# A change to a kernel

A Trainium2 kernel in raw Bass. Each change is traced through the code before it is run; then its result is given, and at the end why.

## The inputs

From the reference program:

~~~python
D_MODEL = 1024
BATCH = 1
SEQ = 256
DEPTH = 2
GRID_W = 64
CTX_LEN = 256
EPS = 1e-6
ROPE_BASE = 10000.0
QBLOCK = 128
N_MOD = 6
MLA_HEADS = 4
MLA_Q_RANK = 256
MLA_KV_RANK = 128
MLA_NOPE = 64
MLA_ROPE = 32
MLA_V = 64
MLA_SCALE = (MLA_NOPE + MLA_ROPE) ** -0.5
SWA_HEADS = 4
SWA_KV_HEADS = 2
SWA_HEAD_DIM = 64
SWA_WINDOW = 128
SWA_SCALE = SWA_HEAD_DIM ** -0.5
DIFF_HEADS = 4
DIFF_QK = 32
DIFF_V = 64
DIFF_SCALE = DIFF_QK ** -0.5
POOL_WINDOWS = (2, 4, 8, 16)
POOL_GROUP = 64
MIX_A = MLA_HEADS * MLA_V
MIX_B = SWA_HEADS * SWA_HEAD_DIM
MIX_C = DIFF_HEADS * DIFF_V
MIX_D = len(POOL_WINDOWS) * POOL_GROUP
D_MIX = MIX_A + MIX_B + MIX_C + MIX_D
IN_SIZES = (MLA_Q_RANK, MLA_KV_RANK, MLA_ROPE,
            SWA_HEADS * SWA_HEAD_DIM, SWA_KV_HEADS * SWA_HEAD_DIM, SWA_KV_HEADS * SWA_HEAD_DIM,
            2 * DIFF_HEADS * DIFF_QK, 2 * DIFF_HEADS * DIFF_QK, DIFF_HEADS * DIFF_V,
            MIX_D)
D_IN = sum(IN_SIZES)
N_EXPERT_GROUPS = 4
D_EXPERT = 512
def setup_inputs(seed: int = 0) -> dict:
    key = jax.random.key(seed)
    ks = jax.random.split(key, 24)
    f32 = jnp.float32
    def nrm(k, shape, scale):
        return jax.random.normal(k, shape, f32) * scale
    return {
        "x": nrm(ks[0], (BATCH, SEQ, D_MODEL), 1.0),
        "c": nrm(ks[1], (BATCH, D_MODEL), 1.0),
        "ctx": nrm(ks[2], (BATCH, CTX_LEN, D_MODEL), 1.0),
        "c_ctx": nrm(ks[3], (D_MODEL,), 1.0),
        "ada_w": nrm(ks[4], (DEPTH, D_MODEL, N_MOD * D_MODEL), 0.5 * D_MODEL ** -0.5),
        "ada_b": nrm(ks[5], (DEPTH, N_MOD * D_MODEL), 0.02),
        "norm_g": 1.0 + nrm(ks[6], (DEPTH, 4, D_MODEL), 0.05),
        "w_in": nrm(ks[7], (DEPTH, D_MODEL, D_IN), D_MODEL ** -0.5),
        "mla_q_gain": 1.0 + nrm(ks[8], (DEPTH, MLA_Q_RANK), 0.05),
        "mla_kv_gain": 1.0 + nrm(ks[9], (DEPTH, MLA_KV_RANK), 0.05),
        "mla_w_uq": nrm(ks[10], (DEPTH, MLA_Q_RANK, MLA_HEADS * (MLA_NOPE + MLA_ROPE)), MLA_Q_RANK ** -0.5),
        "mla_w_ukv": nrm(ks[11], (DEPTH, MLA_KV_RANK, MLA_HEADS * (MLA_NOPE + MLA_V)), MLA_KV_RANK ** -0.5),
        "swa_sink": nrm(ks[12], (DEPTH, SWA_HEADS), 0.5),
        "diff_lambda": nrm(ks[13], (DEPTH, 4, DIFF_QK), 0.1),
        "diff_subln": 1.0 + nrm(ks[14], (DEPTH, DIFF_V), 0.05),
        "pool_w": nrm(ks[15], (DEPTH, len(POOL_WINDOWS), POOL_GROUP, POOL_GROUP), POOL_GROUP ** -0.5),
        "pool_scale": 1.0 + nrm(ks[16], (DEPTH, MIX_D), 0.1),
        "w_out": nrm(ks[17], (DEPTH, D_MIX, D_MODEL), D_MIX ** -0.5),
        "router_gw": nrm(ks[18], (DEPTH, D_MODEL, N_EXPERT_GROUPS), D_MODEL ** -0.5),
        "router_gb": nrm(ks[19], (DEPTH, N_EXPERT_GROUPS), 0.01),
        "router_ew": nrm(ks[20], (DEPTH, D_MODEL, N_EXPERTS), D_MODEL ** -0.5),
        "router_eb": nrm(ks[21], (DEPTH, N_EXPERTS), 0.01),
        "exp_w_gu": nrm(ks[22], (DEPTH, N_EXPERTS, D_MODEL, 2 * D_EXPERT), D_MODEL ** -0.5),
        "exp_w_down": nrm(ks[23], (DEPTH, N_EXPERTS, D_EXPERT, D_MODEL), D_EXPERT ** -0.5),
    }
def setup_inputs(seed=0):
    import zlib
    import numpy as np
    out = dict(_drawn_inputs(seed))
    spreads = {}
    factors = {'mla_kv_gain': 8.0,
     'swa_sink': 64.0,
     'router_gb': 3.499,
     'diff_subln': 5.161,
     'router_eb': 5.585}
    for name, (base, spread) in spreads.items():
        noise = np.random.default_rng([zlib.crc32(name.encode()), seed]).standard_normal(out[name].shape)
        drawn = base * np.exp(spread * noise) if base else spread * noise
        out[name] = jnp.asarray(drawn.astype(out[name].dtype))
    for name, factor in factors.items():
        out[name] = (out[name] * factor).astype(out[name].dtype)
    return out
~~~

## The kernel

This version passes the check below. Parts that the changes do not touch are left out, as marked.

~~~python
import concourse.bass as bass
from concourse import mybir
from contextlib import ExitStack
import numpy as np
F32 = mybir.dt.float32
BF16 = mybir.dt.bfloat16
I32 = mybir.dt.int32
ALU = mybir.AluOpType
ACT = mybir.ActivationFunctionType
AX = mybir.AxisListType
ds = bass.ds
P = 128
D = 1024
KD = D // P
SEQ = 256
NTOK = 512
# ... lines 17 to 19 left out
HEADS = 4
# ... lines 21 to 27 left out
N_EXP, N_GRP, PER_GRP, F_EXP = 16, 4, 4, 512
BLK = 32
MORE = NTOK // BLK - 1
QUADS = P // BLK
MAXBLK = (2 * NTOK + N_EXP * (BLK - 1)) // BLK
COLS = MAXBLK + 3
LAM_INIT = [0.8 - 0.6 * float(np.exp(-0.3 * L)) for L in range(DEPTH)]
# ... lines 35 to 40 left out
def constants():
    cols, parts = 0, []
    def put(name, a):
        nonlocal cols
        full = np.zeros((P, a.shape[1]), np.float32)
        full[:a.shape[0]] = a
        CST[name] = (cols, cols + a.shape[1])
        cols += a.shape[1]
        parts.append(full)
# ... lines 50 to 86 left out
    put("earlier", np.tile((np.arange(4)[None, :] < np.arange(4)[:, None]).reshape(1, 16), (P, 1)))
    for layer, tiles in ((0, 4), (1, 2)):
        put(f"within{layer}", np.tile(np.arange(16 * tiles) % tiles > 0, (P, 1)))
    put("count", np.tile(np.arange(64), (P, 1)))
    put("quad", np.arange(P)[:, None] // BLK)
# ... lines 92 to 97 stand in the diff
    return np.concatenate(parts, 1)
CONSTANTS = constants()
class Marks:
    def __init__(self, nc, ctx, known):
        self.nc, self.ctx, self.known = nc, ctx, known
        self.sems, self.count, self.where, self.bank_of = {}, {}, {}, {}
    def sem(self, name):
        if name not in self.sems:
            self.sems[name] = self.ctx.enter_context(self.nc.semaphore(name))
        return self.sems[name]
    def mark(self, family, *keys, by=1):
        self.count[family] = self.count.get(family, 0) + by
        for key in keys:
            assert key not in self.where, key
            self.where[key] = (family, self.count[family])
        return self.sem(family), by
    def name(self, family, key):
        self.where[key] = (family, self.count[family])
    def at(self, *key):
        if self.known is None:
            return self.sem("unknown"), 1
        family, n = self.known.where[key]
        return self.sem(family), n
    def bank(self, *job):
        return (self.known or self).bank_of.get(job, 0)
def hybrid_block(nc, A, out, known=None):
    ctx = ExitStack()
    with ctx:
        M = Marks(nc, ctx, known)
        mark, at, sem = M.mark, M.at, M.sem
        def sb(name, shape, dt=F32):
            return ctx.enter_context(nc.sbuf_tensor(name, shape, dt))
# ... lines 130 to 134 left out
        ROW_GATE1, ROW_AMP2, ROW_GATE3, ROW_SHIFT2 = range(4)
        EXP_W = 12 * D
        W = [sb(f"weights{i}", [P, EXP_W]) for i in range(2)]
        stage = [W[i // 3][:, i % 3 * 4 * D:(i % 3 + 1) * 4 * D] for i in range(6)]
        x_tok = sb("x_tok", [P, 4, D])
# ... lines 140 to 144 left out
        def part(region, lo, n, s=None, **kw):
            a = region[:, lo:lo + n]
            return a.rearrange(s, **kw) if s else a
        PIECES = ("lo", "hi", "dn")
        pieces = [{name: part(W[i], n * 4 * D, 4 * D) for n, name in enumerate(PIECES)} for i in range(2)]
        pieces.append({"lo": hT[:, :, :].rearrange("p k t -> p (k t)"), "hi": R1[:, :], "dn": spare_w[:, :]})
        w_gu = [[w[name].rearrange("p (k c b j r) -> p k j c b r", k=4, c=2, b=4, j=QUADS) for name in PIECES[0:2]] for w in pieces]
        w_dn = [w["dn"].rearrange("p (k n) -> p k n", k=4) for w in pieces]
# ... lines 153 to 182 left out
        h_scaled = [part(R1, i * D, D) for i in range(2)]
        amp2_row, gate1_row = part(R1, 2 * D, D), part(R1, 3 * D, D)
        gate3_row = [part(W[0], s * D, D) for s in range(2)]
        ya = [part(R1 if i < 2 else spare_w, i % 2 * 2 * D, D) for i in range(4)]
        yb = [part(R1 if i < 2 else spare_w, (i % 2 * 2 + 1) * D, D) for i in range(4)]
        lat = sb("lat", [P, 4 * NTOK])
# ... lines 189 to 191 left out
        y_sb = [part(lat, i * 256, 256) for i in range(2)]
        silu_g, act_rows = (part(lat, 512 + i * P, P) for i in range(2))
        actT = part(lat, 768, P, "p (b s) -> p b s", b=4)
        xg = [part(lat, 896 + i * 256, 256) for i in range(2)]
        xgT = part(lat, 896 + 2 * 256, KD * BLK, "p (k s) -> p k s", k=KD)
# ... lines 197 to 205 left out
        shift2_row = part(spare_w, o, 2 * NTOK)
# ... lines 207 to 209 left out
        ones = sb("ones", [P, P])
        band = sb("band", [P, 2 * SEQ], BF16)
        ident16 = sb("ident16", [P, P], BF16)
        w_uq = sb("w_uq", [P, 2, 384])
# ... lines 214 to 237 left out
        st = sb("st", [P, 8, 8])
# ... lines 239 to 243 left out
        prefix = sb("prefix", [P, 64])
# ... lines 245 to 247 left out
        rs = sb("rs", [P, 40, 4])
# ... lines 249 to 252 left out
        spos_f = sb("spos_f", [P, 2, 8])
        chosen = sb("chosen", [P, 64])
        over, tied = (part(lat, i * 320, 320) for i in range(2))
        at_most, pos_of = part(lat, 640, 64), part(lat, 704, 2 * 64, "p (w c) -> p w c", w=2)
# ... lines 257 to 268 stand in the diff
        ident = C("ident")
        inv_count = C("inv_count").rearrange("p (j t) -> p j t", j=2)
# ... lines 271 to 282 left out
        def uses(place):
            return len(range(place, N_EXP, 3))
# ... lines 285 to 304 left out
        for L in range(DEPTH):
# ... lines 306 to 346 left out
        block = ctx.enter_context(nc.Block())
        @block.tensor
        def _(pe):
# ... lines 350 to 356 left out
            def take(*job, banks=RING):
                bank = min(banks, key=lambda x: taken.get(x, -1))
                reuse(bank, ("read",) + job)
                M.bank_of[job] = bank
                return psum[:, bank, :]
# ... lines 362 to 421 left out
                            tile(name, w, take(name, L), 0, SEQ).then_inc(*mark(S, ("filled", name, L)))
# ... lines 423 to 580 left out
                        nc.tensor.transpose(t[0:64, 0:P], row_src[:, :], ident).then_inc(*mark(S, ("filled", "rowT", L)))
# ... lines 582 to 665 left out
            def route(L):
# ... lines 667 to 670 left out
                nc.tensor.matmul(t[:, 0:n], C("before"), chosen[:, 0:n], start=True, stop=False)
# ... lines 672 to 680 left out
                mm.then_inc(*mark(S, ("filled", "s0", L)))
                pe.wait_ge(*at("slot_hot", L))
                t = take("st", L)
                for i in range(2 * nt):
                    for a in range(QUADS):
# ... lines 686 to 691 stand in the diff
                gu_ps, y_ps = psum[:, 1, :], psum[:, 3, :]
                x_ready, act_ready, actT_ready = sem(f"x_ready{L}"), sem(f"act_ready{L}"), sem(f"actT_ready{L}")
                gu_done, y_done, y_copied = sem(f"gu_done{L}"), sem(f"y_done{L}"), sem(f"y_copied{L}")
                def gate_up(g, place, landed=None):
                    pe.wait_ge(act_ready, g + 1)
                    pe.sem_inc(sem("pe_hold"), 1)
                    pe.wait_ge(x_ready, g + 1)
                    for k in range(KD):
                        w = w_gu[place][k // 4]
                        if landed is not None and k % 4 == 0:
                            pe.wait_ge(sem(f"w_{('lo', 'hi')[k // 4]}{place}"), landed)
                            pe.sem_inc(sem("pe_hold"), 1)
                        for j in range(QUADS):
                            mm = nc.tensor.matmul(gu_ps[BLK * j:BLK * j + BLK, 0:256], xgT[:, k, :], w[:, k % 4, j, :, :, :],
                                                  start=(k == 0), stop=(k == KD - 1), skip_group_check=True)
                        if k == KD // 2 - 1:
                            mm.then_inc(sem(f"lo_done{L}"), 1)
                    mm.then_inc(gu_done, 1)
                def down(g, place):
                    pe.wait_ge(y_copied, g + 1)
                    pe.sem_inc(sem("pe_hold"), 1)
                    pe.wait_ge(actT_ready, g + 1)
                    for b in range(4):
                        for j in range(QUADS):
                            mm = nc.tensor.matmul(y_ps[BLK * j:BLK * j + BLK, 0:256], actT[:, b, :], w_dn[place][:, b, j * 256:(j + 1) * 256],
                                                  start=(b == 0), stop=(b == 3), skip_group_check=True)
                    mm.then_inc(y_done, 1)
                pe.wait_ge(*at("tab", L))
                def expert(triple, place, first=False):
                    before = L * uses(place)
                    n_blocks = pe.value_load(tabs[L][0:1, ds(triple * 3 + (T_NB + place), 1)], min_val=1, max_val=MORE + 1)
                    start = pe.value_load(tabs[L][0:1, ds(triple * 3 + (T_START + place), 1)], min_val=0, max_val=MAXBLK)
                    landed = (triple + (before + 1)) * 16
                    gate_up(start, place, landed)
                    if not first:
                        down(start - 1, (place + 2) % 3)
                    pe.wait_ge(sem(f"w_dn{place}"), landed)
                    pe.sem_inc(sem("pe_hold"), 1)
                    with pe.If(n_blocks > 1):
                        with pe.Fori(start + 1, start + n_blocks) as g:
                            gate_up(g, place)
                            down(g - 1, place)
# ... lines 734 to 773 left out
            pe.wait_ge(*at("ones"))
            for L in range(DEPTH):
                if L:
                    pe.wait_ge(*at("banks_out", L - 1))
                    turn_combined("pe_comb", L, 0)
                project(L)
# ... lines 780 to 787 stand in the diff
                for at_col, lo, hi in ((0, 0, MLA_NOPE), (2 * P, MLA_NOPE, MLA_QK)):
                    dst = w_uq[:, j, at_col:at_col + HEADS * (hi - lo)].rearrange("p (h c) -> p h c", h=HEADS)
                    eng.dma_start(dst, src[:, :, lo:hi]).then_inc(*mark(S, by=16))
# ... lines 791 to 798 left out
        def read(eng, *job):
            eng.wait_ge(*at("filled", *job))
            return psum[:, M.bank(*job), :]
        @block.scalar
        def _(act):
# ... lines 804 to 856 left out
                    act.wait_ge(*at("h_tile", 0, 3))
# ... lines 858 to 863 left out
                    keys = [("read", "kr", L), ("tile", L, "kr")] if g == 3 else []
# ... lines 865 to 876 left out
                        .then_inc(*mark(S, ("read", f"bq{j}", L), ("tile", L, f"bq{j}")))
# ... lines 878 to 907 left out
                a(qr[:, 0:SEQ], src[:, 0:SEQ], ACT.Copy, scale=MLA_SCALE).then_inc(*mark(S, ("read", "qr", L), ("tile", L, "qr")))
# ... lines 909 to 1010 left out
            def route(L):
                S, nt = f"act_route{L}", tiles(L)
                act.wait_ge(*at("g_shift", L))
                a(r4[:, 1, 0:nt, :], r4[:, 0, 0:nt, :], ACT.Exp).then_inc(*mark(S, ("g_exp", L)))
                act.wait_ge(*at("top_diff", L))
                a(rs[:, 7, 0:nt], rs[:, 6, 0:nt], ACT.Exp).then_inc(*mark(S, ("top_exp", L)))
            def experts(L):
                gu_done, silu_ready = sem(f"gu_done{L}"), sem(f"silu_ready{L}")
                y_done, y_copied = sem(f"y_done{L}"), sem(f"y_copied{L}")
                def silu(g):
                    act.wait_ge(gu_done, g + 1)
                    a(silu_g, psum[:, 1, 0:P], ACT.Silu).then_inc(silu_ready, 1)
                def y_out(n, par):
                    act.wait_ge(y_done, n)
                    act.wait_ge(sem(f"y_stored{par}{L}"), ((n + 1) >> 1) * (16 * QUADS))
                    a(y_sb[par], psum[:, 3, 0:256], ACT.Copy).then_inc(y_copied, 1)
                    act.wait_ge(y_copied, n + 1)
                    for j in range(QUADS):
                        act.dma_start(y_rows[ds(n * BLK - BLK, BLK), j * 256:(j + 1) * 256], y_sb[par][BLK * j:BLK * j + BLK, :])\
                            .then_inc(sem(f"y_stored{par}{L}"), 16)
# ... lines 1031 to 1035 left out
                total = act.value_load(tabs[L][0:1, T_TOTAL:T_TOTAL + 1], min_val=N_EXP, max_val=MAXBLK)
# ... lines 1037 to 1039 left out
                with act.Fori(1, (total + 1) >> 1) as pair:
                    for par in range(2):
                        g = pair * 2 + par
                        silu(g)
                        y_out(g, 1 - par)
# ... lines 1045 to 1055 stand in the diff
                    a(rs[:, 22, tt:tt + 1], rs[:, 21, tt:tt + 1], ACT.Exp, scale=-0.5).then_inc(*mark(S, ("y_rstd", L, tt)))
                for s in range(nt // 2):
# ... lines 1058 to 1104 left out
            for L in range(DEPTH):
# ... lines 1106 to 1111 left out
                    a(dlp[:, :, :, 0:1].rearrange("p a b c -> p (a b c)"), dls[:, :], ACT.Exp).then_inc(*mark("act_lam", ("lam_exp",)))
                mix(L)
# ... lines 1114 to 1120 stand in the diff
        def _(v):
            tt_, ts, stt = nc.vector.tensor_tensor, nc.vector.tensor_scalar, nc.vector.scalar_tensor_tensor
# ... lines 1123 to 1288 left out
            def diff_norm(L, q):
# ... lines 1290 to 1294 left out
                tt_(o_, o_, subln[:, L, :].unsqueeze(1).to_broadcast([P, HEADS, 64]), ALU.mult).then_inc(*mark(S, ("om", L, "diff", q)))
            def add_out(L):
                S, n = f"v_out{L}", tiles(L)
                def update(tt):
                    v.wait_ge(*at("gate1_row", L, tt // 2))
# ... lines 1300 to 1305 stand in the diff
                        stt(t, read(v, "ot", L, tt, half), rs[:, 17, tt:tt + 1], gate1_row[:, c], ALU.mult, ALU.mult)\
                            .then_inc(*mark(S, ("read", "ot", L, tt, half)))
                        v.wait_ge(*at("read", "ot", L, tt, half))
                        tt_(x_tok[:, tt, c], x_tok[:, tt, c], t, ALU.add).then_inc(*mark(S, ("x", L, 1, tt, half)))
                def evict(tt):
                    src = read(v, "xt", L, tt, 1).rearrange("p (k t) -> p k t", k=4)
                    nc.vector.tensor_copy(hT[:, 4:8, tt * P:(tt + 1) * P], src).then_inc(*mark(S, ("read", "xt", L, tt, 1), ("xT", L, tt, 1)))
                def scale(tt):
# ... lines 1314 to 1320 stand in the diff
                    v.wait_ge(*at(("x2", L, tt), "rstd"))
                    dst = lg[:, 0:20 * n].rearrange("p (g t j) -> p g t j", g=5, t=n)[:, :, tt, :]
                    stt(dst, read(v, "lg", L, tt)[:, 0:20].rearrange("p (g j) -> p g j", g=5), rs[:, 36, tt:tt + 1],
# ... lines 1324 to 1334 left out
            def x_turn(L, par):
                nc.vector.transpose(xgT[:, :, :].rearrange("p k s -> p (k s)"), xg[par]).then_inc(sem(f"x_ready{L}"), 1)
            def route(L):
                S, nt = f"v_route{L}", q_tokens(L) // P
                n = [0]
                def step(ins, *keys):
                    n[0] += 1
                    ins.then_inc(*mark(S, ("step", L, n[0]), *keys))
                    v.wait_ge(*at("step", L, n[0]))
# ... lines 1344 to 1357 left out
                step(ts(gpick[:, 0:4 * nt].rearrange("p (g t) -> p t g", t=nt), rank[:, 0:4 * nt].rearrange("p (t g) -> p t g", t=nt), 0.0, None, ALU.is_equal))
                step(tt_(chosen[:, 0:ne].rearrange("p (g j t) -> p g t j", g=4, t=nt), at_most[:, 0:ne].rearrange("p (g t j) -> p g t j", g=4, t=nt),
# ... lines 1360 to 1405 stand in the diff
                step(red(s1(0), g_, AX.X, ALU.max))
                step(tt_(r4[:, 0, 0:nt, :], g_, s1(0).unsqueeze(2).to_broadcast([P, nt, 4]), ALU.subtract), ("g_shift", L))
# ... lines 1408 to 1417 left out
                step(ts(s1(5), s1(7), 1.0, None, ALU.add))
# ... lines 1419 to 1424 stand in the diff
                def block(g, par):
                    v.wait_ge(sem(f"gathered{1 - par}{L}"), ((g + 1) >> 1) * 16 + 16)
                    v.sem_inc(sem("v_hold"), 1)
                    v.wait_ge(gu_done, g + 1)
                    x_turn(L, 1 - par)
                    v.wait_ge(silu_ready, g + 1)
                    tt_(act_rows, silu_g, psum[:, 1, P:2 * P], ALU.mult).then_inc(act_ready, 1)
                    if not isinstance(g, int) or g:
                        v.wait_ge(y_done, g)
                        v.sem_inc(sem("v_hold"), 1)
                    v.wait_ge(act_ready, g + 2)
                    nc.vector.transpose(actT[:, :, :].rearrange("p b s -> p (b s)"), act_rows).then_inc(actT_ready, 1)
                    v.wait_ge(actT_ready, g + 1)
                total = v.value_load(tabs[L][0:1, T_TOTAL:T_TOTAL + 1], min_val=N_EXP, max_val=MAXBLK)
# ... lines 1439 to 1507 left out
            nc.vector.tensor_copy(ada_bT[:, :], t[:, P:P + 96]).then_inc(*mark(S0, ("read", "vec")))
# ... lines 1509 to 1518 left out
            for L in range(DEPTH):
# ... lines 1520 to 1524 left out
                    shared_rows()
# ... lines 1526 to 1533 stand in the diff
            def zero_queries(L):
# ... lines 1535 to 1553 left out
                def step(ins, *keys):
                    n[0] += 1
                    ins.then_inc(*mark(S, ("pstep", L, j, n[0]), *keys))
                    g_.wait_ge(*at("pstep", L, j, n[0]))
# ... lines 1558 to 1585 left out
                    g_.wait_ge(*at("filled", "lg", L - 1, tiles(L - 1) - 1))
# ... lines 1587 to 1593 left out
            def vector_row(L, which, s, dst, key):
                src = vec_out[L].rearrange("(j k) p -> j (k p)", k=KD)[2 * which + s]
                g_.dma_start(dst, src.partition_broadcast(P)).then_inc(*mark(f"dma_{key}{s}", (key, L, s), by=16))
            def route(L):
# ... lines 1598 to 1604 left out
                for tt in range(nt):
                    g_.wait_ge(*at("h_scaled", L, tt))
# ... lines 1607 to 1612 stand in the diff
                    dst = h_out.rearrange("p (a k r) -> p k a r", a=QUADS, k=KD)
                    gt(dst, h_scaled[tt % 2].rearrange("p (k a r) -> p k a r", k=KD, a=QUADS),
                       shift2_row.rearrange("p (k a r) -> p k a r", k=KD, a=QUADS), ALU.add).then_inc(*mark(S, ("h_tile", L, tt)))
                    g_.wait_ge(*at("h_tile", L, tt))
# ... lines 1617 to 1622 stand in the diff
                for tt in range(tiles(L)):
                    g_.wait_ge(*at("h_stored", L, tt))
                g_.wait_ge(*at("slot0", L))
                def gather(g, par, made=False):
                    if made:
                        g_.sem_inc(col_ready, 1)
# ... lines 1629 to 1631 left out
                        g_.sem_inc(sem("hold"), 1)
# ... lines 1633 to 1643 left out
                        g_.sem_inc(sem("hold"), 1)
# ... lines 1645 to 1648 left out
                g_.sem_inc(sem("hold"), 1)
# ... lines 1650 to 1653 left out
                g_.sem_inc(sem("hold"), 1)
# ... lines 1655 to 1671 left out
            for L in range(DEPTH):
                zero_queries(L)
                cosines(L)
                pooling(L, 0)
# ... lines 1676 to 1682 stand in the diff
                it = items[n]
                buf = buffers[n]
                if buf in buffers[:n] and it not in [("in", 1, i) for i in range(3)]:
                    last = max(i for i in range(n) if buffers[i] == buf)
                    sp.wait_ge(*at("used", last))
                dst = staged(it) if it[0] != "ada" else stage[buf].rearrange("p (k c) -> p k c", k=2)
# ... lines 1689 to 1701 left out
            for L in range(DEPTH):
# ... lines 1703 to 1705 left out
                    sp.wait_ge(sem(f"{DONE['lo']}{L - 1}"), cum)
# ... lines 1707 to 1734 left out
                sp.wait_ge(*at("filled", "pool", L, 1))
                load_piece(L, 0, 0, "dn")
                for n in (hi - 2, hi - 1):
                    sp.wait_ge(*at("used", n))
                for piece in (("lo", "dn") if L else ("lo", "hi")):
# ... lines 1740 to 1748 stand in the diff
                def next_expert(triple, place):
                    cum = sp.value_load(tabs[L][0:1, ds(triple * 3 + (T_CUM - 3 + place), 1)], min_val=1, max_val=MAXBLK)
                    for piece, done in DONE.items():
                        sp.wait_ge(sem(f"{done}{L}"), cum)
# ... lines 1753 to 1782 left out
~~~

## The check

Each version is built for the chip and then run in the instruction-level simulator with its race detector on. The run must end, and the outputs must be finite and agree with the reference within bounds. A version can fail by a data race, a semaphore race, a deadlock, NaN or inf, wrong values, a read of memory that it has not written, or a refusal by the build. The simulator fills memory that was never written with NaN and refuses most reads of bytes that still belong to an earlier tile.

## Change 1, to the kernel above

~~~diff
--- before.py
+++ after.py
@@ -92,6 +92,7 @@
     for layer, tiles in ((0, 4), (1, 2)):
         put(f"token{layer}", QUADS * np.tile(np.arange(P)[:, None] + P * np.arange(tiles)[None], (1, 2)))
     put("quarter", np.arange(P)[:, None] // DIFF_QK == np.arange(4)[None])
+    put("tokens", np.tile(QUADS * np.arange(SEQ), (P, 1)))
     put("quarter_scaled", (np.arange(P)[:, None] // DIFF_QK == np.arange(4)[None]) * DIFF_SCALE)
     CST["loaded"] = (0, cols)
     put("zeros", np.zeros((P, D // 2)))
@@ -257,12 +258,21 @@
         place_hot = part(lat, 0, 8 * BLK, "p (i s) -> p i s", i=8)
         hot0 = part(lat, 2 * NTOK, 4 * BLK, "p (t s) -> p t s", t=4)
         block_id = part(lat, 3 * NTOK, 8 * COLS, "p (i b) -> p i b", i=8)
+        h_last = [x_tok[:, 2 + tt, :] for tt in range(2)]
+        place_last, place_token, place_weight, hot_parts = (part(lat, o, 4 * BLK, "p (i s) -> p i s", i=4) for o in (896, 1664, 1792, 1920))
+        block_last = part(lat, 1152, 4 * COLS, "p (i b) -> p i b", i=4)
+        hot = part(lat, 1024, 2 * BLK, "p (t s) -> p t s", t=2)
+        assert 1152 + 4 * COLS <= 896 + 2 * 256
+        uq = w_uq[:, :, :].rearrange("p j n -> p (j n)")
+        hot_weight, slot_now = uq[:, 0:SEQ], uq[:, SEQ:SEQ + 2]
+        slot_table = uq[:, 2 * SEQ:2 * SEQ + 2 * COLS].rearrange("p (b w) -> p b w", w=2)
         slots = sb("slots", [P, COLS], I32)
         slot_col = sb("slot_col", [P, 2], I32)
         tabs = [sb(f"tab{L}", [P, 64], I32) for L in range(DEPTH)]
         T_NB, T_START, T_CUM, T_TOTAL = 0, 16, 32, 48
         psum = ctx.enter_context(nc.psum_tensor("psum", [P, 8, 512], F32))
         RING, B_SUM, B_ADA = range(6), 6, 7
+        B_ROWS, B_GU, B_TABLE, B_Y, B_OUT = 0, 1, 2, 3, range(4, 8)
         def C(name, rows_=P):
             a, b = CST[name]
             return cst[0:rows_, a:b]
@@ -686,6 +696,112 @@
                         mm = nc.tensor.matmul(t[BLK * a:BLK * a + BLK, 0:COLS], place_hot[:, i, :], block_id[:, i, :],
                                               start=(i == 0), stop=(i == 2 * nt - 1), skip_group_check=True)
                 mm.then_inc(*mark(S, ("filled", "st", L)))
+            def select(g):
+                pe.wait_ge(sem("hot_ready"), g + 1)
+                if not isinstance(g, int):
+                    pe.sem_inc(sem("pe_hold"), 1)
+                for tt in range(2):
+                    moving = h_last[tt].rearrange("p (k a r) -> p a k r", k=KD, a=QUADS)
+                    for a in range(QUADS):
+                        mm = nc.tensor.matmul(psum[BLK * a:BLK * a + BLK, B_ROWS, 0:256], hot[:, tt, :], moving[:, a, :, :],
+                                              start=(tt == 0), stop=(tt == 1), skip_group_check=True)
+                mm.then_inc(sem("selected"), 1)
+            def route_last():
+                L, S, nt = 1, "pe_route1", 2
+                pe.wait_ge(*at("hot_zero"))
+                for bank in (B_ROWS, B_GU, B_Y, *B_OUT):
+                    if bank in last_read:
+                        pe.wait_ge(*at(*last_read[bank]))
+                for bank in B_OUT:
+                    nc.tensor.matmul(psum[:, bank, :], hot_weight[:, 0:P], x_tok[:, 0, 0:512], start=True, stop=True, skip_group_check=True)
+                pe.wait_ge(*at("chosen", L))
+                t = take("rk", L, banks=(B_TABLE,))
+                n = 16 * nt
+                nc.tensor.matmul(t[:, 0:n], C("before"), chosen[:, 0:n], start=True, stop=False)
+                nc.tensor.matmul(t[:, 0:n], ones[:, :], prefix[:, 0:n], start=False, stop=True)
+                nc.tensor.matmul(t[:, n:n + 16], ones[:, :], prefix[:, 0:n].rearrange("p (e t) -> p e t", t=nt)[:, :, nt - 1], start=True, stop=True)\
+                    .then_inc(*mark(S, ("filled", "rk", L)))
+                for tt in range(nt):
+                    pe.wait_ge(*at("h_tile", L, tt))
+                select(0)
+            def slot_tables():
+                L, S = 1, "pe_route1"
+                for job, key, places_ in ((("st", L), ("slot_hot", L), place_token), (("wt", L), ("place_weight", L), place_weight)):
+                    pe.wait_ge(*at(*key))
+                    t = take(*job, banks=(B_TABLE,))
+                    for i in range(4):
+                        for a in range(QUADS):
+                            mm = nc.tensor.matmul(t[BLK * a:BLK * a + BLK, 0:COLS], places_[:, i, :], block_last[:, i, :],
+                                                  start=(i == 0), stop=(i == 3), skip_group_check=True)
+                    mm.then_inc(*mark(S, ("filled", *job)))
+            def experts_last():
+                L = 1
+                gu_ps, y_ps = psum[:, B_GU, :], psum[:, B_Y, :]
+                x_ready, act_ready, actT_ready = sem(f"x_ready{L}"), sem(f"act_ready{L}"), sem(f"actT_ready{L}")
+                gu_done, y_done, y_copied = sem(f"gu_done{L}"), sem(f"y_done{L}"), sem(f"y_copied{L}")
+                def gate_up(g, place, landed=None):
+                    pe.wait_ge(act_ready, g + 1)
+                    pe.sem_inc(sem("pe_hold"), 1)
+                    pe.wait_ge(x_ready, g + 1)
+                    for k in range(KD):
+                        w = w_gu[place][k // 4]
+                        if landed is not None and k % 4 == 0:
+                            pe.wait_ge(sem(f"w_{('lo', 'hi')[k // 4]}{place}"), landed)
+                            pe.sem_inc(sem("pe_hold"), 1)
+                        for j in range(QUADS):
+                            mm = nc.tensor.matmul(gu_ps[BLK * j:BLK * j + BLK, 0:256], xgT[:, k, :], w[:, k % 4, j, :, :, :],
+                                                  start=(k == 0), stop=(k == KD - 1), skip_group_check=True)
+                        if k == KD // 2 - 1:
+                            mm.then_inc(sem(f"lo_done{L}"), 1)
+                    mm.then_inc(gu_done, 1)
+                def down(done, place):
+                    pe.wait_ge(y_copied, done)
+                    pe.sem_inc(sem("pe_hold"), 1)
+                    pe.wait_ge(actT_ready, done)
+                    for b in range(4):
+                        for j in range(QUADS):
+                            mm = nc.tensor.matmul(y_ps[BLK * j:BLK * j + BLK, 0:256], actT[:, b, :], w_dn[place][:, b, j * 256:(j + 1) * 256],
+                                                  start=(b == 0), stop=(b == 3), skip_group_check=True)
+                    mm.then_inc(y_done, 1)
+                def add_rows(count):
+                    pe.wait_ge(sem("hot_weighted"), count)
+                    pe.sem_inc(sem("pe_hold"), 1)
+                    pe.wait_ge(y_copied, count)
+                    for tt in range(2):
+                        for j in range(QUADS):
+                            mm = nc.tensor.matmul(psum[:, B_OUT[j], tt * 256:(tt + 1) * 256], hot_weight[BLK * j:BLK * j + BLK, tt * P:(tt + 1) * P],
+                                                  y_sb[0][BLK * j:BLK * j + BLK, :], start=False, stop=True, skip_group_check=True)
+                    mm.then_inc(sem("rows_added"), 1)
+                def block(g, place, place_before, landed=None):
+                    gate_up(g, place, landed)
+                    select(g + 1)
+                    down(g, place_before)
+                    add_rows(g)
+                gate_up(0, 0, (uses(0) + 1) * 16)
+                select(1)
+                slot_tables()
+                pe.wait_ge(*at("tab", L))
+                def expert(triple, place, first=False):
+                    n_blocks = pe.value_load(tabs[L][0:1, ds(triple * 3 + (T_NB + place), 1)], min_val=1, max_val=MORE + 1)
+                    start = pe.value_load(tabs[L][0:1, ds(triple * 3 + (T_START + place), 1)], min_val=0, max_val=MAXBLK)
+                    landed = (triple + (uses(place) + 1)) * 16
+                    if not first:
+                        block(start, place, (place + 2) % 3, landed)
+                    pe.wait_ge(sem(f"w_dn{place}"), landed)
+                    pe.sem_inc(sem("pe_hold"), 1)
+                    with pe.If(n_blocks > 1):
+                        with pe.Fori(start + 1, start + n_blocks) as g:
+                            block(g, place, place)
+                for place in range(3):
+                    expert(0, place, first=(place == 0))
+                with pe.Fori(1, N_EXP // 3) as triple:
+                    for place in range(3):
+                        expert(triple, place)
+                expert(N_EXP // 3, 0)
+                total = pe.value_load(tabs[L][0:1, T_TOTAL:T_TOTAL + 1], min_val=N_EXP, max_val=MAXBLK)
+                down(total, 0)
+                add_rows(total)
+                add_rows(total + 1)
             def experts(L):
                 for bank in (1, 3):
                     pe.wait_ge(*at(*last_read[bank]))
@@ -780,8 +896,12 @@
                 latent_projections(L)
                 mix(L)
                 project_out(L)
-                route(L)
-                experts(L)
+                if L == 0:
+                    route(L)
+                    experts(L)
+                else:
+                    route_last()
+                    experts_last()
         def small_weights(eng, L, S):
             for j in range(2):
                 src = A["mla_w_uq"][L].rearrange("(j p) (h c) -> p j h c", p=P, h=HEADS)[:, j, :, :]
@@ -1045,11 +1165,37 @@
                 with act.If((total & 1) < 1):
                     y_out(total, 1)
                 act.sem_inc(sem("hold_act"), 1)
+            def experts_last():
+                L = 1
+                gu_done, silu_ready = sem(f"gu_done{L}"), sem(f"silu_ready{L}")
+                y_done, y_copied = sem(f"y_done{L}"), sem(f"y_copied{L}")
+                def silu(g):
+                    act.wait_ge(gu_done, g + 1)
+                    a(silu_g, psum[:, B_GU, 0:P], ACT.Silu).then_inc(silu_ready, 1)
+                def y_out(n):
+                    act.wait_ge(y_done, n)
+                    act.wait_ge(sem("rows_added"), n)
+                    a(y_sb[0], psum[:, B_Y, 0:256], ACT.Copy).then_inc(y_copied, 1)
+                act.wait_ge(*at("tab", L))
+                act.sem_inc(y_copied, 1)
+                total = act.value_load(tabs[L][0:1, T_TOTAL:T_TOTAL + 1], min_val=N_EXP, max_val=MAXBLK)
+                silu(0)
+                with act.Fori(1, total) as g:
+                    silu(g)
+                    y_out(g)
+                y_out(total)
+                act.wait_ge(sem("rows_added"), total + 1)
+                act.sem_inc(sem("hold_act"), 1)
             def combine(L):
                 S, nt = f"act_comb{L}", tiles(L)
                 def y_stats(tt):
-                    act.wait_ge(*at("y_sum", L, tt))
-                    a(yb[tt], ya[tt], ACT.Square, accum_out=rs[:, 20, tt:tt + 1]).then_inc(*mark(S, ("y_sq", L, tt)))
+                    if L:
+                        src = psum[:, 4:8, tt * 256:(tt + 1) * 256]
+                        ins = a(yb[tt].rearrange("p (j c) -> p j c", j=4), src, ACT.Square, accum_out=rs[:, 20, tt:tt + 1])
+                    else:
+                        act.wait_ge(*at("y_sum", L, tt))
+                        ins = a(yb[tt], ya[tt], ACT.Square, accum_out=rs[:, 20, tt:tt + 1])
+                    ins.then_inc(*mark(S, ("y_sq", L, tt)))
                     act.wait_ge(*at("y_sq", L, tt))
                     a(rs[:, 21, tt:tt + 1], rs[:, 20, tt:tt + 1], ACT.Ln, scale=1.0 / D, bias=C("eps")).then_inc(*mark(S, ("y_ln", L, tt)))
                     act.wait_ge(*at("y_ln", L, tt))
@@ -1114,7 +1260,10 @@
                 project_out(L)
                 route(L)
                 act.preload_act_table(ACT.Silu)
-                experts(L)
+                if L == 0:
+                    experts(L)
+                else:
+                    experts_last()
                 act.preload_act_table_set(LN_EXP)
                 combine(L)
         @block.vector
@@ -1300,6 +1449,9 @@
                     v.wait_ge(*at(("o", L, tt), "rstd"))
                     if tt >= 2:
                         v.wait_ge(*at("h_tile", L, tt - 2))
+                    if L and tt == 0:
+                        v.wait_ge(*at("filled", "qn", L, 1))
+                        nc.vector.memset(hot_weight, 0.0).then_inc(*mark(S, ("hot_zero",)))
                     for half in range(2):
                         c = slice(half * 512, half * 512 + 512)
                         t = h_scaled[tt % 2][:, c]
@@ -1314,7 +1466,7 @@
                     v.wait_ge(*at("amp2_row", L, tt // 2))
                     v.wait_ge(*at(("x2", L, tt), "rstd"))
                     v.wait_ge(*at("x", L, 1, tt, 1))
-                    stt(h_scaled[tt % 2], x_tok[:, tt, :], rs[:, 36, tt:tt + 1], amp2_row, ALU.mult, ALU.mult)\
+                    stt(h_last[tt] if L else h_scaled[tt % 2], x_tok[:, tt, :], rs[:, 36, tt:tt + 1], amp2_row, ALU.mult, ALU.mult)\
                         .then_inc(*mark(S, ("h_scaled", L, tt)))
                 def logits(tt):
                     v.wait_ge(*at("read", "rt_c", L))
@@ -1360,46 +1512,61 @@
                          gpick[:, 0:4 * nt].rearrange("p (g t) -> p g t", t=nt).unsqueeze(3).to_broadcast([P, 4, nt, 4]), ALU.mult))
                 step(nc.vector.tensor_tensor_scan(prefix[:, 0:ne], C(f"within{L}"), chosen[:, 0:ne], 0.0, ALU.mult, ALU.add),
                      ("chosen", L))
-                tt_(rs[:, 38, 0:nt], C(f"token{L}")[:, 0:nt], chosen[:, 0:nt], ALU.mult).then_inc(*mark(S, ("token0", L)))
+                if L == 0:
+                    tt_(rs[:, 38, 0:nt], C(f"token{L}")[:, 0:nt], chosen[:, 0:nt], ALU.mult).then_inc(*mark(S, ("token0", L)))
                 for which in range(2):
                     ts(at_most[:, 0:ne], rank[:, 4 * nt:20 * nt], float(which), None, ALU.is_equal).then_inc(*mark(S, ("ranked", L, which)))
                     v.wait_ge(*at("ranked", L, which))
                     step(tt_(picked[:, which, 0:ne].rearrange("p (t g j) -> p g t j", g=4, t=nt), at_most[:, 0:ne].rearrange("p (g t j) -> p g t j", g=4, t=nt),
                              gpick[:, 0:4 * nt].rearrange("p (g t) -> p g t", t=nt).unsqueeze(3).to_broadcast([P, 4, nt, 4]), ALU.mult))
                 t = read(v, "rk", L)
-                step(tt_(hot0[:, 0:nt, :], t[:, 0:nt].unsqueeze(2).to_broadcast([P, nt, BLK]),
+                first_hot, value = (hot0, rs[:, 38, 0:nt]) if L == 0 else (hot, chosen[:, 0:nt])
+                step(tt_(first_hot[:, 0:nt, :], t[:, 0:nt].unsqueeze(2).to_broadcast([P, nt, BLK]),
                          C("count")[:, 0:BLK].unsqueeze(1).to_broadcast([P, nt, BLK]), ALU.is_equal))
-                v.wait_ge(*at("token0", L))
-                step(tt_(hot0[:, 0:nt, :], hot0[:, 0:nt, :], rs[:, 38, 0:nt].unsqueeze(2).to_broadcast([P, nt, BLK]), ALU.mult), ("hot0", L))
+                if L == 0:
+                    v.wait_ge(*at("token0", L))
+                step(tt_(first_hot[:, 0:nt, :], first_hot[:, 0:nt, :], value.unsqueeze(2).to_broadcast([P, nt, BLK]), ALU.mult), ("hot0", L))
+                if L:
+                    v.sem_inc(sem("hot_ready"), 1)
+                    v.sem_inc(sem(f"act_ready{L}"), 1)
+                    v.sem_inc(sem("hot_weighted"), 1)
                 step(ts(cnt_i[:, 0, :], t[:, ne:ne + 16], float(BLK - 1), None, ALU.add))
                 step(ts(cnt_i[:, 1, :], cnt_i[:, 0, :], -BLK, None, ALU.bitwise_and))
                 step(ts(nb32[:, 1:17], cnt_i[:, 1, :], float(BLK), None, ALU.max))
                 step(nc.vector.tensor_tensor_scan(start32[:, :], ones[:, 0:17], nb32[:, :], 0.0, ALU.mult, ALU.add))
-                first = read(v, "s0", L)
-                ts(slot_col[:, 0:1], first[:, 0:1], C("quad"), None, ALU.add).then_inc(*mark(S, ("read", "s0", L), ("slot0", L)))
+                if L == 0:
+                    first = read(v, "s0", L)
+                    ts(slot_col[:, 0:1], first[:, 0:1], C("quad"), None, ALU.add).then_inc(*mark(S, ("read", "s0", L), ("slot0", L)))
+                else:
+                    rows_turn(1)
                 place = vals[:, 0, 0:ne].rearrange("p (t e) -> p t e", t=nt)
                 step(tt_(place, t[:, 0:ne].rearrange("p (e t) -> p t e", t=nt), start32[:, 0:16].unsqueeze(1).to_broadcast([P, nt, 16]), ALU.add), ("read", "rk", L))
                 step(tt_(pos_of[:, :, 0:ne], picked[:, :, 0:ne], vals[:, 0, 0:ne].unsqueeze(1).to_broadcast([P, 2, ne]), ALU.mult))
                 step(red(rs[:, 11:13, 0:nt], pos_of[:, :, 0:ne].rearrange("p w (t e) -> p w t e", t=nt), AX.X, ALU.add))
                 step(nc.vector.tensor_copy(spos[:, 0:2 * nt].rearrange("p (w t) -> p w t", w=2), rs[:, 11:13, 0:nt]), ("spos", L))
                 n2 = 2 * nt
+                in_block, in_token, blocks = (place_hot, place_hot, block_id) if L == 0 else (place_last, place_token, block_last)
                 ts(spos_t[:, 0, 0:n2], spos[:, 0:n2], BLK - 1, None, ALU.bitwise_and)
                 step(ts(spos_t[:, 1, 0:n2], spos[:, 0:n2], 5, None, ALU.logical_shift_right))
                 step(nc.vector.tensor_copy(spos_f[:, :, 0:n2], spos_t[:, :, 0:n2]))
-                tt_(place_hot[:, 0:n2, :], spos_f[:, 0, 0:n2].unsqueeze(2).to_broadcast([P, n2, BLK]),
+                tt_(in_block[:, 0:n2, :], spos_f[:, 0, 0:n2].unsqueeze(2).to_broadcast([P, n2, BLK]),
                     C("count")[:, 0:BLK].unsqueeze(1).to_broadcast([P, n2, BLK]), ALU.is_equal).then_inc(*mark(S, ("place_hot", L)))
-                tt_(block_id[:, 0:n2, :], spos_f[:, 1, 0:n2].unsqueeze(2).to_broadcast([P, n2, COLS]),
+                tt_(blocks[:, 0:n2, :], spos_f[:, 1, 0:n2].unsqueeze(2).to_broadcast([P, n2, COLS]),
                     C("count")[:, 0:COLS].unsqueeze(1).to_broadcast([P, n2, COLS]), ALU.is_equal).then_inc(*mark(S, ("block_id", L)))
                 v.wait_ge(*at("place_hot", L))
-                tt_(place_hot[:, 0:n2, :], place_hot[:, 0:n2, :], C(f"token{L}").unsqueeze(2).to_broadcast([P, n2, BLK]), ALU.mult)\
+                tt_(in_token[:, 0:n2, :], in_block[:, 0:n2, :], C(f"token{L}").unsqueeze(2).to_broadcast([P, n2, BLK]), ALU.mult)\
                     .then_inc(*mark(S, ("slot_hot", L)))
+                if L:
+                    v.wait_ge(*at("block_id", L))
+                    hot_rows(1)
                 for off, src in ((T_NB, nb32[:, 1:17]), (T_START, start32[:, 0:16]), (T_CUM, start32[:, 1:17]), (T_TOTAL, start32[:, 16:17])):
                     ins = ts(tabs[L][:, off:off + src.shape[1]], src, 1.0 / BLK, None, ALU.mult)
                 step(ins, ("tab", L))
-                t = read(v, "st", L)
-                ts(slots[:, :], t[:, 0:COLS], C("quad"), None, ALU.add).then_inc(*mark(S, ("read", "st", L), ("slots", L)))
-                v.wait_ge(sem(f"gathered0{L}"), 16)
-                x_turn(L, 0)
+                if L == 0:
+                    t = read(v, "st", L)
+                    ts(slots[:, :], t[:, 0:COLS], C("quad"), None, ALU.add).then_inc(*mark(S, ("read", "st", L), ("slots", L)))
+                    v.wait_ge(sem(f"gathered0{L}"), 16)
+                    x_turn(L, 0)
                 def s1(i):
                     return rs[:, i, 0:nt]
                 g_ = lg[:, 0:4 * nt].rearrange("p (t g) -> p t g", t=nt)
@@ -1419,6 +1586,60 @@
                 step(nc.vector.reciprocal(s1(8), s1(5)))
                 step(tt_(s1(9), s1(8), s1(4), ALU.mult))
                 step(tt_(s1(10), s1(9), s1(7), ALU.mult), ("weights", L))
+                if L:
+                    step(tt_(place_weight.rearrange("p (w t) s -> p w t s", w=2), place_last.rearrange("p (w t) s -> p w t s", w=2),
+                             rs[:, 9:11, 0:nt].unsqueeze(3).to_broadcast([P, 2, nt, BLK]), ALU.mult), ("place_weight", L))
+                    for which, job in enumerate(("st", "wt")):
+                        nc.vector.tensor_copy(slot_table[:, :, which], read(v, job, L)[:, 0:COLS]).then_inc(*mark(S, ("read", job, L)))
+            def rows_turn(count):
+                v.wait_ge(sem("selected"), count)
+                if not isinstance(count, int):
+                    v.sem_inc(sem("v_hold"), 1)
+                nc.vector.transpose(xgT[:, :, :].rearrange("p k s -> p (k s)"), psum[:, B_ROWS, 0:256]).then_inc(sem("x_ready1"), 1)
+            def hot_rows(g):
+                in_g = block_last[:, :, ds(g, 1)].to_broadcast([P, 4, BLK])
+                tt_(hot_parts, place_last, in_g, ALU.mult).then_inc(sem("hot_parts"), 1)
+                v.wait_ge(sem("hot_parts"), g)
+                tt_(hot, hot_parts[:, 0:2, :], hot_parts[:, 2:4, :], ALU.add).then_inc(sem("hot_ready"), 1)
+            def experts_last():
+                L = 1
+                gu_done, silu_ready = sem(f"gu_done{L}"), sem(f"silu_ready{L}")
+                act_ready, actT_ready, y_done = sem(f"act_ready{L}"), sem(f"actT_ready{L}"), sem(f"y_done{L}")
+                def weigh_rows(n):
+                    v.wait_ge(sem("rows_added"), n)
+                    v.sem_inc(sem("v_hold"), 1)
+                    nc.vector.tensor_copy(slot_now.unsqueeze(1), slot_table[:, ds(n - 1, 1), :]).then_inc(sem("slot_now"), 1)
+                    v.wait_ge(sem("slot_now"), n)
+                    ts(hot_weight, C("tokens"), slot_now[:, 0:1], slot_now[:, 1:2], ALU.is_equal, ALU.mult).then_inc(sem("hot_weighted"), 1)
+                def block(g):
+                    v.wait_ge(silu_ready, g + 1)
+                    v.sem_inc(sem("v_hold"), 1)
+                    tt_(act_rows, silu_g, psum[:, B_GU, P:2 * P], ALU.mult).then_inc(act_ready, 1)
+                    rows_turn(g + 2)
+                    if not isinstance(g, int):
+                        v.wait_ge(y_done, g)
+                        v.sem_inc(sem("v_hold"), 1)
+                    v.wait_ge(act_ready, g + 2)
+                    nc.vector.transpose(actT[:, :, :].rearrange("p b s -> p (b s)"), act_rows).then_inc(actT_ready, 1)
+                    v.wait_ge(actT_ready, g + 1)
+                    hot_rows(g + 2)
+                total = v.value_load(tabs[L][0:1, T_TOTAL:T_TOTAL + 1], min_val=N_EXP, max_val=MAXBLK)
+                v.wait_ge(*at("read", "wt", L))
+                block(0)
+                with v.Fori(1, total) as g:
+                    block(g)
+                    weigh_rows(g)
+                weigh_rows(total)
+            def combine_last():
+                S, L = "v_comb1", 1
+                v.wait_ge(*at("gate3_row", L, 0))
+                for tt in range(2):
+                    v.wait_ge(*at("y_rstd", L, 1))
+                    dst = ya[tt].rearrange("p (j c) -> p j c", j=4)
+                    stt(dst, psum[:, 4:8, tt * 256:(tt + 1) * 256], rs[:, 22, tt:tt + 1], gate3_row[0].rearrange("p (j c) -> p j c", j=4),
+                        ALU.mult, ALU.mult).then_inc(*mark(S, ("y_norm", L, tt)))
+                    v.wait_ge(*at("y_norm", L, tt))
+                    tt_(ya[tt], ya[tt], x_tok[:, tt, :], ALU.add).then_inc(*mark(S, ("x", L, 2, tt)))
             def experts(L):
                 x_ready, gu_done, silu_ready = sem(f"x_ready{L}"), sem(f"gu_done{L}"), sem(f"silu_ready{L}")
                 act_ready, actT_ready, y_done = sem(f"act_ready{L}"), sem(f"actT_ready{L}"), sem(f"y_done{L}")
@@ -1526,8 +1747,12 @@
                 mix(L)
                 add_out(L)
                 route(L)
-                experts(L)
-                combine(L)
+                if L == 0:
+                    experts(L)
+                    combine(L)
+                else:
+                    experts_last()
+                    combine_last()
         @block.gpsimd
         def _(g_):
             gt = nc.gpsimd.tensor_tensor
@@ -1607,6 +1832,10 @@
                     if tt == 1 and nt > 2:
                         vector_row(L, ROW_GATE1, 1, gate1_row, "gate1_row")
                         vector_row(L, ROW_AMP2, 1, amp2_row, "amp2_row")
+                    if L:
+                        g_.wait_ge(*at("shift2_row", L, 0))
+                        gt(h_last[tt], h_last[tt], shift2_row, ALU.add).then_inc(*mark(S, ("h_tile", L, tt)))
+                        continue
                     if tt:
                         g_.wait_ge(*at("h_stored", L, tt - 1))
                     g_.wait_ge(*at("shift2_row", L, tt // 2))
@@ -1617,6 +1846,13 @@
                     g_.dma_start(h_rows[L][tt * P:(tt + 1) * P, :], h_out).then_inc(*mark(f"dma_h{tt}", ("h_stored", L, tt), by=16))
                     if tt == 1 and nt > 2:
                         vector_row(L, ROW_SHIFT2, 1, shift2_row, "shift2_row")
+            def experts_last():
+                L = 1
+                g_.wait_ge(*at("tab", L))
+                total = g_.value_load(tabs[L][0:1, T_TOTAL:T_TOTAL + 1], min_val=N_EXP, max_val=MAXBLK)
+                g_.wait_ge(sem(f"lo_done{L}"), total)
+                g_.sem_inc(sem("hold"), 1)
+                vector_row(L, ROW_GATE3, 0, gate3_row[0], "gate3_row")
             def experts(L):
                 x_ready, col_ready = sem(f"x_ready{L}"), sem(f"col_ready{L}")
                 h_parts = h_rows[L].rearrange("t (a c) -> (t a) c", a=QUADS)
@@ -1676,7 +1912,10 @@
                 pooling(L, 1)
                 vectors(L)
                 route(L)
-                experts(L)
+                if L == 0:
+                    experts(L)
+                else:
+                    experts_last()
         @block.sync
         def _(sp):
             def load(n):
@@ -1740,9 +1979,10 @@
                     load_piece(L, 1, 1, piece)
                 sp.wait_ge(*at("filled", "lg", L, tiles(L) - 1))
                 for tt in range(tiles(L)):
-                    sp.wait_ge(*at("h_stored", L, tt))
+                    sp.wait_ge(*at("h_tile" if L else "h_stored", L, tt))
                 load_piece(L, 2, 2, "lo")
-                sp.wait_ge(sem(f"gathered0{L}"), 16)
+                if L == 0:
+                    sp.wait_ge(sem(f"gathered0{L}"), 16)
                 load_piece(L, 2, 2, "hi")
                 load_piece(L, 2, 2, "dn")
                 sp.wait_ge(*at("tab", L))
~~~

### Trace

1. Hunks in order.
- Constants: `tokens` (256 columns) goes in before `loaded`.
- Buffers: views of `lat` (`place_last` 896, `hot` 1024, `block_last` 1152, `place_token` 1664, `place_weight` 1792, `hot_parts` 1920), of `x_tok` (`h_last`) and of `w_uq` (`hot_weight`, `slot_now`, `slot_table`), plus bank names.
- PE: `select`, `route_last`, `slot_tables`, `experts_last`, with semaphores `hot_ready`, `selected`, `hot_weighted`, `rows_added`.
- ACT: `experts_last`, and `y_stats` reading banks 4 to 7.
- DVE: `hot_zero`, `h_last`, the route branches, `rows_turn`, `hot_rows`, `experts_last`, `combine_last`.
- Pool: in-place shift add, late `gate3_row`.
- SP: waits on `h_tile`, no `gathered0` in layer 1.

2. Space in `lat`. `MAXBLK` is 1520 // 32 = 47 and `COLS` is 50. `block_last` covers 1152 to 1352. `xgT` covers 1408 to 1664, `place_token` 1664 to 1792, `place_weight` to 1920, `hot_parts` to 2048. `actT` ends at 896, where `place_last` starts, and that ends at 1024, where `hot` (64 columns) starts. No live pair overlaps. In `uq`, of 768 columns, `hot_weight` is 0 to 256, `slot_now` 256 to 258, `slot_table` 512 to 612. The only printed growth is 1 KiB for `tokens`; the full total cannot be formed.

3. Does `select` give the layout that the transpose needs? `moving` is `p a k r`, so partition 32a+s, column 32k+r gets h[128k+32a+r] of the slot's token. The 32×32 transpose puts it at `xgT[32a+r, k, s]`, the same place the old path used through `h_out`. The transpose has a single PSUM input, which VectorE may read. Empty slots give zero rows. Layout agrees.

4. `hot` for block 0 is (rank == s) times `chosen[:, 0:nt]`, expert 0's columns in (e t) order. For later blocks the parts are ordered (w t), so `0:2` plus `2:4` adds the two choices for each tile. The greatest index is g+2 with g = total-1, thus at most 48, below 50.

5. Is `hot` overwritten while PE reads it? `rows_turn(1)` waits `selected` 1 before `hot_rows(1)` raises `hot_ready` to 2. In `block(g)`, `rows_turn(g + 2)` waits for select(g+1), and only then does `hot_rows(g + 2)` run. `hot_parts` reaches exactly g at each `v.wait_ge(sem("hot_parts"), g)`. Its next overwrite follows a `selected` value that itself needed the former `hot_ready`. Safe on all trips.

6. Bank 0 and `xgT`. select(g+1) follows gate_up(g), which waited `x_ready` g+1, so the earlier transpose has read the bank. `rows_turn(g + 2)` overwrites `xgT` after `selected` g+2, which comes after gate_up(g) in PE order; the Trainium skill's TensorE page says matmuls complete in program order. Ordered both ways.

7. Counting the loop. Starts: `act_ready` 1, `hot_weighted` 1, `y_copied` 1.
- g=0: gate_up and select(1); DVE `block(0)` makes `act_ready` 2, `x_ready` 2, `actT_ready` 1, `hot_ready` 3.
- g=1: gate_up needs 2 and 2, select(2) needs 3, down(1) needs `y_copied` 1 and `actT_ready` 1, add_rows(1) needs 1 and 1. Then `rows_added` is 1, `y_out(1)` makes `y_copied` 2, `weigh_rows(1)` makes `hot_weighted` 2.
- Middle, g=10: add_rows(10) waits 10 and 10, made by `y_out(9)` and `weigh_rows(9)`, both for block 8. The pair matches.
- End: down(total), add_rows(total), then `y_out(total)` and `weigh_rows(total)` need `rows_added` total, and add_rows(total+1) follows.
DVE's last `rows_turn` wants total+1 selections, and select(0) to select(total) supplies them. No cycle remains.

8. The first add has no y yet. add_rows(1) multiplies `y_sb[0]`, `lat[:, 0:256]`, by zeroed `hot_weight`. Could a NaN sit there? Layer 0 writes that range by `y_out` with `par` 0, and the router reuses it for `over`. The bytes are finite, so the product is zero. `y_out(1)` overwrites them only after `rows_added` 1.

9. Accumulation in banks 4 to 7. The matmul with `hot_weight[:, 0:P]` and 512 moving columns, `start=True`, writes zeros and sets the bits of every column, so later `start=False` matmuls add. No other matmul with `start=True` enters these banks: the table jobs are pinned to bank 2. In `add_rows` bank 4+j is only written by row tile j, so the Trainium skill's PSUM warning about different row tiles in one bank is not met. Start partition 96 is a legal row tile.

10. Is x_tok tile 0 written when the zero matmul reads it? `hot_zero` comes before the update, but `route_last` follows `project_out`, whose `xt` jobs work from the updated x. The waits of those transposes are left out. Whether banks 6 and 7 appear in `last_read` is also not printed; the `hot_zero` wait covers DVE's reads before that memset.

11. Weights. `slot_table[32a+s, b]` is 4·token, exact in fp32, and `tokens` is 4·t. `hot_weight` is the weight at the token's column, contracted over s. `slot_now` is fp32 in both scalars, and the copy is waited by `slot_now` n. The rewrite of `hot_weight` waits `rows_added` n. The copies into `slot_table` are covered by `at("read", "wt", L)`. Correct.

12. `w_uq` reuse: the memset waits `("filled", "qn", L, 1)`, the last of the readers of columns 0 to 256. The rope columns and the second half are written much later, behind PE jobs that DVE has waited for. The registration of the `qn` key is left out.

13. `h_last` overwrites context tiles, which layer 1 does not output. DVE scales, Pool adds after `h_scaled`, and PE waits `h_tile` before select(0). SP may now load R1 early. The readers of `amp2_row`, `gate1_row` and the scratch in R1 end before the last `h_scaled`, and `h_tile` covers that. `shift2_row` is last read by the `h_tile` adds too.

14. `gate3_row[0]` is `W[0]` columns 0 to D, the "lo" piece of place 0. Pool waits `lo_done1` ≥ total, so every lo-half matmul has finished. Fine.

15. Could ACT and DVE collide on banks 4 to 7 in combine? `combine_last` waits `y_rstd` of tile 1 even for tile 0, so both Square reads are finished. ACT itself waits `rows_added` total+1, which also ends PE's use of R1 before `yb` is written. The store of the result reads lines not printed; the key `("x", L, 2, tt)` is supplied.

16. Nothing found fails on the printed lines. The riskiest new access is DVE's read of banks 4 to 7 beside ACT's, closed by `v.wait_ge(*at("y_rstd", L, 1))`; next is the first add onto old `y_sb[0]` bytes, closed by the zeroed `hot_weight`. Some doubt stays with unseen key names and the space total. The forecast is a pass.

Verdict before the run: it passes the check (chance of passing: 77 in 100).

### Result

The version passed the check. It also gave the right result on a Trainium2 chip.

## Why change 1 passed

A near version failed with a data race:

~~~text
PsumBankConflict: PSUM bank conflict (core 0): DVE READ(psum) and the earlier Activation READ(psum) both use PSUM bank 4, partitions 0-31, and nothing orders them: the earlier instruction is Activation instruction #806 and engine DVE is only synchronized with Activation instructions through #805.
Prior Instruction I-6407 : ACT Activation out=[dt.float32@R1_set+3072:[[4096, 128], [1, 1024]], dt.float32@rs_set+81:[[160, 128], [1, 1]]] in=[dt.float32@psum_set+2304:[[4096, 128], [512, 4], [1, 256]], 0, 1, 0] func=ActivationFunctionType.Square  update:S[act_comb1]++1
[cut]
~~~

From that version to this one:

~~~diff
--- before.py
+++ after.py
@@ -1635,5 +1635,5 @@
                 v.wait_ge(*at("gate3_row", L, 0))
                 for tt in range(2):
-                    v.wait_ge(*at("y_rstd", L, tt))
+                    v.wait_ge(*at("y_rstd", L, 1))
                     dst = ya[tt].rearrange("p (j c) -> p j c", j=4)
                     stt(dst, psum[:, 4:8, tt * 256:(tt + 1) * 256], rs[:, 22, tt:tt + 1], gate3_row[0].rearrange("p (j c) -> p j c", j=4),
~~~

The easiest place to break is banks 4 to 7 in the last combine. Both engines now read them directly: ACT's Square takes `src = psum[:, 4:8, tt * 256:(tt + 1) * 256]`, and DVE's `stt(dst, psum[:, 4:8, ...` takes the same four banks. The tiles use different columns of the same banks, so waiting for tile 0's statistics alone is not enough.

The near version waited for `y_rstd` of `tt`. Its message names ACT's Square with input offset 2304 = 4·512 + 256 and accumulator `rs_set+81` = 20·4 + 1: tile 1's Square. DVE was synchronized only through ACT #805, likely tile 0's last Exp, and #806 is the named Square. DVE's side is likely the tile 0 `stt`.

This version writes `v.wait_ge(*at("y_rstd", L, 1))`. Tile 1's Exp follows its Square through `y_sq` and `y_ln`, so both Squares have ended before DVE's first read. The message gives the rule of ordering per bank and partitions. The PSUM page agrees: two readers collide even at disjoint columns. The layer 0 path needs no such wait, since its Square reads `ya[tt]` in SBUF.

PE's last writes end earlier, by `act.wait_ge(sem("rows_added"), total + 1)`. The chip result was right as well.

The trace in hindsight. The forecast was right. Step 15 decided it: it named the shared banks 4 to 7 and the wait on tile 1 "even for tile 0", which is exactly the line that differs from the near version. Steps 7 and 9 close the other large risks, the semaphore counts and the accumulation. Step 10 rests on left-out waits and on an unseen `last_read`, step 12 on an unprinted `qn` key, step 15 on an unprinted store, and step 2 on a total that cannot be formed; the pass settles that the build fits and the checker found these orders sufficient.

To carry over. When a change makes two engines read matmul results straight from PSUM, check their ordering by bank and partitions rather than by columns: a per-tile wait leaves the other tile's read of the same banks open.
